# A change to a kernel

A Trainium2 kernel in Tile. Each change is traced through the code before it is run; then its result is given, and at the end why.

## The inputs

From the reference program:

~~~python
D_MODEL = 1024
BATCH = 1
SEQ = 1024
DEPTH = 2
CHUNK = 64
HG_HEADS = 4
HG_DK = 128
HG_W = HG_HEADS * HG_DK
RET_HEADS = 4
RET_DK = 128
RET_DV = 256
RET_QK = RET_HEADS * RET_DK
RET_V = RET_HEADS * RET_DV
ML_HEADS = 4
ML_DK = 128
ML_DV = 256
ML_QK = ML_HEADS * ML_DK
ML_V = ML_HEADS * ML_DV
CONV_W = 4
D_FF = 4 * D_MODEL
EPS = 1e-6
GATE_CAP = 15.0
ROPE_BASE = 10000.0
N_EVEN = (DEPTH + 1) // 2
N_ODD = DEPTH // 2
EVEN_IN = 4 * HG_W + 2 * RET_QK + 2 * RET_V
EVEN_OUT = HG_W + RET_V
ODD_IN = 2 * ML_QK + 2 * ML_V + 2 * ML_HEADS
kernel_name = 'hybrid_hgrn2_retnet_mlstm'
_drawn_inputs = setup_inputs
def setup_inputs(seed: int = 0) -> dict:
    key = jax.random.key(seed)
    ks = jax.random.split(key, 16)
    f32 = jnp.float32
    def nrm(k, shape, fan_in):
        return jax.random.normal(k, shape, f32) * fan_in ** -0.5
    x = jax.random.normal(ks[0], (BATCH, SEQ, D_MODEL), f32)
    norm_g = 1.0 + 0.05 * jax.random.normal(ks[1], (DEPTH, 4, D_MODEL), f32)
    hg_lower_bound = 0.5 * jax.random.normal(ks[2], (DEPTH + 1, HG_W), f32)
    ev_w_in = nrm(ks[3], (N_EVEN, D_MODEL, EVEN_IN), D_MODEL)
    ev_hg_norm_g = 1.0 + 0.05 * jax.random.normal(ks[4], (N_EVEN, HG_DK), f32)
    ev_ret_norm_g = 1.0 + 0.05 * jax.random.normal(ks[5], (N_EVEN, RET_DV), f32)
    ev_w_out = nrm(ks[6], (N_EVEN, EVEN_OUT, D_MODEL), EVEN_OUT)
    od_w_in = nrm(ks[7], (N_ODD, D_MODEL, ODD_IN), D_MODEL)
    od_conv_w = nrm(ks[8], (N_ODD, CONV_W, 2 * ML_QK), CONV_W)
    od_conv_b = 0.02 * jax.random.normal(ks[9], (N_ODD, 2 * ML_QK), f32)
    kg1, kg2 = jax.random.split(ks[10])
    i_bias = 0.1 * jax.random.normal(kg1, (N_ODD, ML_HEADS), f32)
    f_bias = jnp.linspace(3.0, 6.0, ML_HEADS, dtype=f32)[None, :] + 0.1 * jax.random.normal(kg2, (N_ODD, ML_HEADS), f32)
    od_gate_b = jnp.stack([i_bias, f_bias], axis=1)
    od_ml_norm_g = 1.0 + 0.05 * jax.random.normal(ks[11], (N_ODD, ML_DV), f32)
    od_w_out = nrm(ks[12], (N_ODD, ML_V, D_MODEL), ML_V)
    mlp_w1 = nrm(ks[13], (DEPTH, D_MODEL, D_FF), D_MODEL)
    mlp_w2 = nrm(ks[14], (DEPTH, D_FF, D_MODEL), D_FF)
    return {'x': x, 'norm_g': norm_g, 'hg_lower_bound': hg_lower_bound,
            'ev_w_in': ev_w_in, 'ev_hg_norm_g': ev_hg_norm_g, 'ev_ret_norm_g': ev_ret_norm_g,
            'ev_w_out': ev_w_out, 'od_w_in': od_w_in, 'od_conv_w': od_conv_w, 'od_conv_b': od_conv_b,
            'od_gate_b': od_gate_b, 'od_ml_norm_g': od_ml_norm_g, 'od_w_out': od_w_out,
            'mlp_w1': mlp_w1, 'mlp_w2': mlp_w2}
def setup_inputs(seed=0):
    import zlib
    import numpy as np
    out = dict(_drawn_inputs(seed))
    spreads = {}
    factors = {'hg_lower_bound': 3.128, 'od_conv_b': 8.0}
    for name, (base, spread) in spreads.items():
        noise = np.random.default_rng([zlib.crc32(name.encode()), seed]).standard_normal(out[name].shape)
        drawn = base * np.exp(spread * noise) if base else spread * noise
        out[name] = __import__('jax').numpy.asarray(drawn.astype(out[name].dtype))
    for name, factor in factors.items():
        out[name] = (out[name] * factor).astype(out[name].dtype)
    return out
~~~

## The kernel

This version passes the check below. Parts that the changes do not touch are left out, as marked.

~~~python
from contextlib import ExitStack, contextmanager
import concourse.bass as bass
import concourse.tile as tile
from concourse import mybir
from concourse._compat import with_exitstack
F32 = mybir.dt.float32
F32R = mybir.dt.float32r
BF16 = mybir.dt.bfloat16
U8 = mybir.dt.uint8
AF = mybir.ActivationFunctionType
ALU = mybir.AluOpType
PSUM = bass.MemoryType.PSUM
P = 128
SEQ = 1024
D = 1024
NH = 4
HALF = 512
NT = HALF // P
NK = D // P
EPS = 1e-6
GATE_CAP = 15.0
DK_SCALE = 128.0 ** -0.5
ROOT = D ** -0.5
LEVELS = (1, 2, 4, 8, 16, 32, 64)
GAMMA = [1.0 - 2.0 ** (-5.0 - h) for h in range(NH)]
PV_GPRE = 0
PV_LB = 32
PV_HG = 44
PV_RET = 45
PV_ML = 47
PV_CW = 49
PV_CB = 81
PV_N = 89
CS_ID = 0
CS_QD = 128
CS_QDR = 132
CS_KD = 136
CS_N = 140
EV_JOBS = ("ph0", "gh0", "pr0", "gr0", "ph1", "pr1", "gr1", "ph2", "gh2", "ph3", "pr2", "gr2", "pr3", "gr3")
EV_K = (0, 4, 5, 1, 6, 7, 2, 3, 8, 9, 10, 11)
OD_JOBS = ("p0", "g0", "p1", "g1", "p2", "g2", "p3", "g3")
UE = 2 * 8 + 4 * 6 + 12
UO = 2 * 4 + 4 * 4 + 8
class Home:
    def tile(self, *args, **kwargs):
        return self.pool.tile(*args, **kwargs)
class Homes:
    def __init__(self, named, tags, other):
        self.named, self.tags, self.other = named, tags, other
    def tile(self, *args, **kwargs):
        home = self.named if kwargs.get("tag") in self.tags else self.other
        return home.tile(*args, **kwargs)
@with_exitstack
def hybrid_kernel(ctx, tc, x, norm_g, pv_d, cs_d, mk_d, dec_d, cos_d, sin_d, wg_d, gb_d, w_ev, w_od, w_mlp, out):
    nc = tc.nc
    cp = ctx.enter_context(tc.tile_pool(name="cp", bufs=1))
    wp = ctx.enter_context(tc.tile_pool(name="wp", bufs=3))
    sm = ctx.enter_context(tc.tile_pool(name="sm", bufs=4))
    kt, rl, rr, pj, ms, ml, m8, mr, mg, my, mh, pl, pr = (Home() for _ in range(13))
    XT = ("z0", "z1", "x2", "x3")
    rg = Homes(rl, {*XT, "tmp", "a0", "a1", "a2", "a3"}, rr)
    live = {}
    def open_pool(home, name, side, bufs=1, **kind):
        live[name] = tc.tile_pool(name=name, bufs=bufs, side=side, reuse_waits="tile", **kind)
        home.pool = live[name].__enter__()
    def close(*names):
        for n in names:
            live.pop(n).__exit__(None, None, None)
    def open_left(with_kt=True):
        open_pool(rl, "rl", "left")
        if with_kt:
            open_pool(kt, "kt", "left", 28)
    def open_ms():
        open_pool(ms, "ms", "left", 4, space=PSUM)
    def open_right():
        open_pool(rr, "rr", "right")
        open_pool(pj, "pj", "right", 4, space=PSUM)
    def pieces(tags, name, shape=(512,), dtype=F32):
        return [rg.tile([P, *shape], dtype, tag=z, name=f"{name}{z}") for z in tags]
    def joined(tag, name, dtype=F32):
        t = rg.tile([P, 2, HALF], dtype, tag=tag, name=name)
        return t[:, 0], t[:, 1]
    def bank(pool, name):
        return pool.tile([P, 512], F32, tag="bank", name=name)
    pv = cp.tile([P, PV_N], F32, name="pv")
    cs = cp.tile([P, CS_N], F32, name="cs")
    ident = cs[:, CS_ID:CS_ID + P]
    nhalf = cp.tile([P, 1], F32, name="nhalf")
    nc.vector.memset(nhalf, -0.5)
    xs = [[tc.dram_tile([NT, P, D], F32, name=f"xs{s}_{j}") for j in range(2)] for s in range(3)]
    def x_src(s, t):
        return x[t * P:(t + 1) * P, :] if s == 0 else xs[s - 1][t // NT][t % NT]
    def x_dst(s, t):
        return out[t * P:(t + 1) * P, :] if s == 3 else xs[s][t // NT][t % NT]
    def rsq(dst, mean, plus=EPS):
        nc.gpsimd.tensor_scalar(out=dst, in0=mean, scalar1=plus, scalar2=None, op0=ALU.add)
        nc.gpsimd.tensor_tensor(out=dst, in0=dst, in1=nhalf, op=ALU.pow)
    def mean_sq(x, root, acc, junk=None):
        if junk is None:
            junk = sm.tile([P, 512], BF16, tag="junk", bufs=1, name="junk")[:, :x.shape[-1]]
        nc.scalar.activation(out=junk, in_=x, func=AF.Square, scale=root, accum_out=acc)
    def scratch(name):
        t = rg.tile([P, 512], F32, tag="tmp", bufs=2, name=name)
        return t, t.bitcast(BF16)
    raws = []
    MLP_UNITS = [0, 2, 4, 3, 5, 0, 1, 2, 3, 4, 5, *range(6, 60), 60, 63, 61, 62, 60, 63, 61, 62]
    RING = (0, 2, 4)
    kept = {}
    def mixer_raws(w, jobs, n):
        first, second, u = [], [], 0
        for job in jobs:
            m = 4 if job[0] == "g" else 2
# ... lines 113 to 115 left out
            if m == 4:
                kept[n, job] = [[tc.dram_tile([P, 1024], F32, name=f"kw{n}_{job}_{o}{z}") for z in "hl"] for o in range(7)]
                mine = [(F32R, z) for o in RING for z in kept[n, job][o]]
            second += mine
        last = [w[i] for i in range(u, n)]
        return first + last + second + last
    raws += mixer_raws(w_ev, EV_JOBS, UE)
    raws += [w_mlp[u] for u in MLP_UNITS]
    raws += mixer_raws(w_od, OD_JOBS, UO)
    raws += [w_mlp[64 + u] for u in MLP_UNITS]
    NRAW = 4
    loaded, count = [], {"taken": 0, "freed": 0, "given": 0}
    def pump():
        while len(loaded) < min(count["freed"] + NRAW, len(raws)):
            i = len(loaded)
            dtype, src = raws[i] if isinstance(raws[i], tuple) else (F32, raws[i])
            raw = wp.tile([P, 1024], dtype, tag="raw", bufs=NRAW, name=f"raw{i}")
            nc.sync.dma_start(out=raw if dtype == F32 else raw.bitcast(F32), in_=src)
            loaded.append(raw)
    def take_raw():
        pump()
        n = count["taken"]
        count["taken"] += 1
        return loaded[n]
    def free_raw(n=1):
        count["freed"] += n
        pump()
    def split_w(dst, src):
        hi, lo = dst
        nc.scalar.copy(out=hi, in_=src)
        nc.vector.tensor_tensor(out=lo, in0=src, in1=hi.bitcast(F32), op=ALU.subtract)
    def new_pair(i):
        return (wp.tile([P, 1024], F32R, tag="hi", name=f"whi{i}"),
                wp.tile([P, 1024], F32R, tag="lo", name=f"wlo{i}"))
    def std_prep(i):
        raw = take_raw()
        hl = new_pair(i)
        split_w(hl, raw)
        free_raw()
        return hl
    def operands(wide):
        if wide:
            a11, a21, a22, a12 = (take_raw() for _ in range(4))
            t = wp.tile([P, 1024], F32, tag="ws", bufs=1, name="ws")
        else:
# ... lines 161 to 163 left out
            t = wp.tile([P, 1024], F32, tag="ws", bufs=1, name="ws")[:, 0:512]
        def op(o, x0, x1, f):
            nc.vector.tensor_tensor(out=o, in0=x0, in1=x1, op=f)
# ... lines 167 to 182 left out
    def begun_operands():
        def op(o, x0, x1, f):
            nc.vector.tensor_tensor(out=o, in0=x0, in1=x1, op=f)
        def blocks():
            r1, r2 = take_raw(), take_raw()
            t = wp.tile([P, 1024], F32, tag="ws", bufs=1, name="ws")[:, 0:512]
            a11, a12, a21, a22 = r1[:, 0:512], r1[:, 512:1024], r2[:, 0:512], r2[:, 512:1024]
            op(t, a21, a22, ALU.add)
            return t, a11, a12, a21, a22
        for p in range(2):
            raw = take_raw()
            t = wp.tile([P, 1024], F32, tag="ws", bufs=1, name="ws")[:, 0:512]
# ... lines 195 to 210 left out
        def elements():
            if begun:
                yield from begun_operands()
            for p in range(begun, n):
                yield from operands(False)
        gen = elements()
        total = 7 * n - 2 * begun
        def prep(j):
            def run(i):
                hl = new_pair(i)
                for e in range(min(2, total - 2 * j)):
                    c = slice(e * 512, (e + 1) * 512)
                    split_w((hl[0][:, c], hl[1][:, c]), next(gen))
                if 2 * j + 2 >= total:
                    next(gen, None)
                return hl
            return run
# ... lines 228 to 231 left out
            def run(i):
                hl = new_pair(i)
                if o == 0:
                    gen.append(operands(True))
                split_w(hl, next(gen[0]))
                if o == 6:
                    next(gen[0], None)
                if keep:
                    for d, z in zip(keep[o], hl):
                        nc.sync.dma_start(out=d, in_=z.bitcast(F32))
                return hl
            return run
        return [prep(o) for o in range(7)]
    held = {}
    def kept_preps(keep):
        def prep(o):
            def run(i):
                if o in RING:
                    held[i] = 2
                    return take_raw(), take_raw()
                hl = new_pair(i)
                for d, z in zip(keep[o], hl):
                    nc.sync.dma_start(out=z.bitcast(F32), in_=d)
                return hl
            return run
        return [prep(o) for o in range(7)]
    def mixer_plan(jobs, n, outs):
        units = []
        for prep in (group_preps, kept_preps):
            for job in jobs:
                units += prep(kept[n, job]) if job[0] == "g" else pair_preps(1)
            units += [std_prep] * outs
        return units
    BEGUN = 3
    def mlp_plan():
        units = [std_prep] * BEGUN + pair_preps(16, BEGUN)
        for _ in range(7):
            units += group_preps()
        return units + [std_prep] * 8
    plan = mixer_plan(EV_JOBS, UE, 12) + mlp_plan() + mixer_plan(OD_JOBS, UO, 8) + mlp_plan()
    ready = []
    def take_first():
        for _ in range(2):
            ready.append(plan[len(ready)](len(ready)))
    def next_units(j):
        n = count["given"]
        count["given"] += j
        for i in [i for i in held if i < n]:
            free_raw(held.pop(i))
        while len(ready) < min(n + 3, len(plan)):
            ready.append(plan[len(ready)](len(ready)))
        return ready[n:n + j]
    def next_unit():
        return next_units(1)[0]
    def pair_product(hT, o, acc, hi, lo):
        first = o in (0, 1, 3)
        for k in range(4):
            c = slice(k * P, (k + 1) * P)
            h, l = hT[k][o]
            more = not first
            nc.tensor.matmul(acc, hi[:, c], h, start=first and k == 0, stop=False, skip_group_check=more)
            nc.tensor.matmul(acc, hi[:, c], l, start=False, stop=False, skip_group_check=more)
            nc.tensor.matmul(acc, lo[:, c], h, start=False, stop=k == 3, skip_group_check=more)
    def group_product(hT, o, acc, hi, lo):
        first = o in (0, 1, 3)
        for k, t in [(k, t) for k in range(4) for t in range(2)]:
            w = slice(k * 256, (k + 1) * 256)
            h, l = hT[k][o]
            c = slice(t * P, (t + 1) * P)
            a = acc[:, t]
            nc.tensor.matmul(a, h[:, c], hi[:, w], start=first and k == 0 and t == 0, stop=False, skip_group_check=True)
            nc.tensor.matmul(a, l[:, c], hi[:, w], start=False, stop=False, skip_group_check=True)
            nc.tensor.matmul(a, h[:, c], lo[:, w], start=False, stop=k == 3, skip_group_check=True)
    def add(o, x0, x1):
        nc.vector.tensor_tensor(out=o, in0=x0, in1=x1, op=ALU.add)
    def combine(product, acc, p1, p5, c11, c12, c21, c22, last=AF.Copy):
        X, Y, Z = acc
# ... lines 309 to 322 left out
    FIRST = (ms, ms, pj)
    L, R = slice(0, 256), slice(256, 512)
    def quads(c1, c2):
        return c1[:, L], c1[:, R], c2[:, L], c2[:, R]
    def accs(nm, pools):
        return [bank(z, nm + c) for z, c in zip(pools, "xyz")]
    def proj_pair(hT, nm, blocks, state=None, last=AF.Copy, pools=(pj, pj, pj)):
        state = {"e": 0} if state is None else state
        acc = [z[:, 0:256] for z in accs(nm, pools)]
        def product(o, a):
            e = state["e"]
            state["e"] += 1
            if e % 2 == 0:
                state["w"] = next_unit()
            c = slice((e % 2) * 512, (e % 2 + 1) * 512)
            pair_product(hT, o, a, *(z[:, c] for z in state["w"]))
        p1 = rg.tile([P, 512], F32, tag="p1", bufs=2, name=nm + "p")
        combine(product, acc, p1[:, 0:256], p1[:, 256:512], *blocks, last=last)
    def proj_group(hT, nm, blocks, pools=(pj, pj, pj)):
        acc = [z.rearrange("p (t n) -> p t n", t=2) for z in accs(nm, pools)]
        def part():
            return rg.tile([P, 2, 256], F32, tag="p1", bufs=2, name=nm + "p")
        def product(o, a):
            group_product(hT, o, a, *next_unit())
        combine(product, acc, part(), part(), *blocks)
    def proj_tok(kts, name, joint=1):
        pss = [bank(pj, f"{name}_{t}") for t in range(NT)]
        n = len(kts) // 2
        groups = [[u] for u in range(n - joint)] + [list(range(n - joint, n))]
        for us in groups:
            ws = next_units(len(us))
            for t in range(NT):
                c = slice(t * P, (t + 1) * P)
                for u, (hi, lo) in zip(us, ws):
                    for k in range(2):
                        h, l = kts[2 * u + k]
                        w = slice(k * 512, (k + 1) * 512)
                        nc.tensor.matmul(pss[t], h[:, c], hi[:, w], start=(u == 0 and k == 0), stop=False)
                        nc.tensor.matmul(pss[t], l[:, c], hi[:, w], start=False, stop=False)
                        nc.tensor.matmul(pss[t], h[:, c], lo[:, w], start=False, stop=(u == n - 1 and k == 1))
        return pss
    def split_scaled(ps, gain, name):
        hi = kt.tile([P, HALF], F32R, tag="kt", name=name + "h")
        nc.scalar.activation(out=hi, in_=ps, func=AF.Copy, scale=gain)
        lo = kt.tile([P, HALF], F32R, tag="kt", name=name + "l")
        nc.vector.scalar_tensor_tensor(out=lo, in0=ps, scalar=gain, in1=hi.bitcast(F32),
                                       op0=ALU.mult, op1=ALU.subtract)
        return hi, lo
    rstd = {}
    hTs = {}
    def right_sums(stage):
        b11, b12, t1, t2, b21, t3, b22, t4 = (z[:, c] for z in stage for c in (L, R))
        for o, x0, x1 in ((t1, b12, b11), (t2, b22, t1), (t3, b22, b12), (t4, b21, t2)):
            nc.vector.tensor_tensor(out=o, in0=x0, in1=x1, op=ALU.subtract)
    def right_split(stage, k, p11, tiles):
        def split(dst, src):
            nc.scalar.copy(out=dst[0], in_=src)
            nc.vector.tensor_tensor(out=dst[1], in0=src, in1=dst[0].bitcast(F32), op=ALU.subtract)
        c = slice((k % 2) * 256, (k % 2 + 1) * 256)
        ops = [tuple(z[:, c] for z in p11)]
        split(ops[0], stage[0][:, L])
        for j in range(3):
            pt = tiles(j)
            split(pt, stage[j + 1])
            ops += [tuple(y[:, c] for y in pt) for c in (L, R)]
        return ops
    def load_x(s, half):
        xn = []
        for t in range(NT):
            xt = rg.tile([P, D], F32, tag=f"x{t}", name=f"xn{s}_{half}_{t}")
            nc.sync.dma_start(out=xt, in_=x_src(s, half * NT + t))
            xn.append(xt)
        return xn
    def pre_norm(s, half, xn, staging):
        if s == 0 and half == 0:
            nc.sync.dma_start(out=cs, in_=cs_d)
            nc.sync.dma_start(out=pv, in_=pv_d)
            take_first()
        for t, xt in enumerate(xn):
            if s == 0:
                r = sm.tile([P, 1], F32, tag="rs", name=f"r0_{half}_{t}")
                mean_sq(xt, ROOT, r, scratch(f"j0_{half}_{t}")[1])
                rsq(r, r)
                nc.vector.tensor_scalar_mul(xt, xt, r)
            else:
                nc.scalar.activation(out=xt, in_=xt, func=AF.Copy, scale=rstd[half, t])
        hT = []
        def columns(k):
            return [[xt[:, (k + 4 * j) * P:(k + 4 * j + 1) * P] for xt in xn] for j in range(2)]
        def flip(k, cols):
            ps = bank(ms, f"tp{s}_{half}_{k}")
            for t in range(NT):
                nc.tensor.transpose(out=ps[:, t * P:(t + 1) * P], in_=cols[t], identity=ident)
            return ps, pv[:, PV_GPRE + s * 8 + k:PV_GPRE + s * 8 + k + 1]
        def pair_tile(nm):
            return tuple(kt.tile([P, HALF], F32R, tag="kt", name=f"bT{s}_{half}_{nm}{z}") for z in "hl")
        for k in range(4):
            stage = staging(f"xb{s}_{half}_{k}_", k)
            sa = stage[0]
            b11, b12, t1, t2, b21, t3, b22, t4 = (z[:, c] for z in stage for c in (L, R))
            cols = columns(k)
            ps, g = flip(k, cols[0])
            nc.scalar.activation(out=sa, in_=ps, func=AF.Copy, scale=g)
            ps, g = flip(k + 4, cols[1])
            nc.scalar.activation(out=b21, in_=ps[:, L], func=AF.Copy, scale=g)
            nc.scalar.activation(out=b22, in_=ps[:, R], func=AF.Copy, scale=g)
            right_sums(stage)
            if k % 2 == 0:
                p11 = pair_tile(f"a{k}")
            hT.append(right_split(stage, k, p11, lambda j: pair_tile(f"{'bcd'[j]}{k}")))
        hTs[s, half] = hT
    def load_grow(s):
        g = cp.tile([P, D], F32, tag="grow", name=f"grow{s}")
        row = norm_g[2 * s + 1:2 * s + 2, :]
        nc.sync.dma_start(out=g, in_=row.broadcast_to([P, D]))
        return g
    def post_sq(p, t, n, ss, dst, grow):
        mean_sq(p, ROOT, ss[t][:, n:n + 1])
        if n == 0:
            nc.gpsimd.tensor_scalar(out=ss[t][:, 0:1], in0=ss[t][:, 0:1], scalar1=EPS, scalar2=None, op0=ALU.add)
        nc.vector.tensor_tensor(out=dst, in0=p, in1=grow[:, n * 512:(n + 1) * 512], op=ALU.mult)
    def post_finish(s, half, t, y0, p1, ss, grow, tags=("z0", "z1")):
        y1, junk = scratch("ptmp")
        post_sq(p1, t, 1, ss, y1, grow)
        rs = sm.tile([P, 1], F32, tag="rs", name=f"rs{s}_{half}_{t}")
        rsq(rs, ss[t][:, 1:2], ss[t][:, 0:1])
        xt = rg.tile([P, D], F32, tag=tags[t % len(tags)], name=f"xr{s}_{half}_{t}")
# ... lines 450 to 454 left out
        r = cp.tile([P, 1], F32, tag=f"rstd{half}_{t}", name=f"r{s}_{half}_{t}")
# ... lines 456 to 459 left out
    def post_sums(s, half):
        return [sm.tile([P, 2], F32, tag=f"pss{t}", bufs=2, name=f"pss{s}_{half}_{t}") for t in range(NT)]
    def mixer_out(s, half, yT, nxt, y0_tags, stage_tags):
        grow = load_grow(s)
        ss = post_sums(s, half)
        xn = load_x(*nxt)
        p0 = proj_tok(yT, f"o{s}_{half}_0")
        y0 = pieces(y0_tags, f"y0_{s}_{half}")
        for t in range(NT):
            post_sq(p0[t], t, 0, ss, y0[t], grow)
        pre_norm(*nxt, xn, lambda nm, k: pieces(stage_tags[k % 2], nm))
        p1 = proj_tok(yT, f"o{s}_{half}_1")
        for t in range(NT):
            post_finish(s, half, t, y0[t], p1[t], ss, grow)
    def mixer_last(s, yT):
        grow = load_grow(s)
        ss = post_sums(s, 1)
        p0 = proj_tok(yT, f"o{s}_1_0")
        y0 = pieces(("a0", "a1", "a2", "a3"), f"y0_{s}_1")
        for t in range(NT):
            post_sq(p0[t], t, 0, ss, y0[t], grow)
# ... lines 481 to 484 left out
        for t in range(NT):
            xt = post_finish(s, 1, t, y0[t], p1[t], ss, grow, XT)
            parts = [kt.tile([P, HALF], F32, tag="kt", name=f"xk{s}_{t}_{n}") for n in range(2)]
# ... lines 488 to 493 left out
    def even_begin():
        ev_state["hg"] = rg.tile([P, NH, P], F32, tag="hgs", name="s_hg")
        ev_state["rt"] = rg.tile([P, NH, 256], F32, tag="st", name="s_rt")
        mk = rg.tile([P, 6, P], U8, name="mk")
        mkf = rg.tile([P, D], F32, tag="z0", name="mkf")
        nc.sync.dma_start(out=mkf[:, 0:6 * P], in_=mk_d)
        nc.vector.tensor_copy(out=mk, in_=mkf[:, 0:6 * P].rearrange("p (m t) -> p m t", m=6))
        ev_state["mk"] = mk
        dec = rg.tile([P, NH * P], F32, tag="dec", name="dec")
        nc.sync.dma_start(out=dec, in_=dec_d)
        ev_state["dec"] = dec
    lbt = cp.tile([P, 2, NH], F32, name="lbt")
    def make_lb():
        v = pv[:, PV_LB:PV_LB + 12].rearrange("p (r h) -> p r h", r=3)
        m = sm.tile([P, NH], F32, tag="lb", bufs=2, name="lbm")
        nc.vector.tensor_tensor(out=m, in0=v[:, 0], in1=v[:, 1], op=ALU.max)
        nc.vector.tensor_tensor(out=m, in0=m, in1=v[:, 2], op=ALU.max)
        e = cp.tile([P, 3, NH], F32, name="lbe")
# ... lines 512 to 514 left out
        t = sm.tile([P, NH], F32, tag="lb", bufs=2, name="lbs")
# ... lines 516 to 520 left out
    def transposed_split(y, c0, gain, name):
        ps = bank(ms, name + "p")
        for t in range(NT):
            nc.tensor.transpose(out=ps[:, t * P:(t + 1) * P], in_=y[t // 2][:, t % 2, c0:c0 + P], identity=ident)
        return split_scaled(ps, gain, name)
    gate_tiles = {}
    def gates_tile(half, h):
        if h % 2 == 0:
            gate_tiles["t"] = rg.tile([P, 4, 2, 256], F32, tag=f"y{h // 2}", name=f"gate{half}_{h}")
        t = gate_tiles["t"]
        return [t[:, 2 * (h % 2) + j] for j in range(2)]
    def silu_gate(c, nm, gain=1.0):
        for j in range(2):
            tmp = rg.tile([P, 2, 256], F32, tag="tmp", bufs=2, name=nm + f"sg{j}")
            nc.scalar.activation(out=tmp, in_=c[j], func=AF.Sigmoid)
            nc.vector.scalar_tensor_tensor(out=c[j], in0=c[j], scalar=gain, in1=tmp, op0=ALU.mult, op1=ALU.mult)
    def scan_states(home, nm):
        t = rg.tile([P, 257], F32, tag="sc", bufs=1, name=nm + "sc")[:, :home.shape[1]]
        return [home, t, home, t, home]
    def hg_chain(half, h, hT):
        nm = f"hg{half}_{h}"
        mk = ev_state["mk"]
        if h % 2 == 0:
            qp, ks = joined("x0", nm + "qk")
            tt, st = joined("x1", nm + "ts")
            ktm, = pieces(("a0",), nm + "kt")
        else:
            qp, ks, tt, st, ktm = pieces(("a1", "a2", "a3", "a4", "a5"), nm + "c")
        st = st.rearrange("p (c t) -> p c t", c=NT)
        proj_pair(hT, nm + "p", quads(tt, qp), pools=FIRST if h == 0 else (pj, pj, pj))
# ... lines 551 to 585 left out
        for m in LEVELS:
# ... lines 587 to 595 left out
            nc.vector.tensor_tensor(out=s_end, in0=s_end, in1=f_end, op=ALU.mult)
        ps = bank(ms, nm + "kt")
        for c in range(NT):
            nc.tensor.transpose(out=ps[:, c * P:(c + 1) * P], in_=ks[:, c * P:(c + 1) * P], identity=ident)
        nc.scalar.copy(out=ktm, in_=ps)
        return qp, tt, st, ktm
    def hg_values(half, h, hT):
        nm = f"hv{half}_{h}"
        v = pieces(("a6", "a7"), nm + "v", (2, 256))
        g = pieces((("a8", "a9"), ("a10", "a11"))[h // 2], nm + "g", (2, 256))
        proj_group(hT, nm, (*v, *g))
        silu_gate(g, nm)
        return v, g
    def hg_scan(half, h, chain, v, g):
        nm = f"hg{half}_{h}"
# ... lines 611 to 614 left out
        for c in range(NT):
            pb = bank(ms, nm + f"o{c}")
            o, u = pb[:, 0:P], pb[:, P:2 * P]
            ss = sm.tile([P, 1], F32, tag="hss", name=nm + f"ss{c}")
            rs = sm.tile([P, 1], F32, tag="hrs", name=nm + f"rs{c}")
# ... lines 620 to 637 left out
    def rope(c, cos, sin):
        tmp = rg.tile([P, HALF], F32, tag="tmp", bufs=2, name="rtmp")
        nc.vector.tensor_tensor(out=tmp[64:128], in0=c[0:64], in1=sin[0:64], op=ALU.mult)
        nc.vector.tensor_tensor(out=tmp[0:64], in0=c[64:128], in1=sin[64:128], op=ALU.mult)
        nc.vector.tensor_tensor(out=c, in0=c, in1=cos, op=ALU.mult)
        nc.vector.tensor_tensor(out=c, in0=c, in1=tmp, op=ALU.add)
    def rt_keys(half, h, hT, cos, sin):
        nm = f"rt{half}_{h}"
# ... lines 646 to 649 left out
        rope(rq, cos, sin)
        ps = bank(ms, nm + "kt")
        for c in range(NT):
            nc.tensor.transpose(out=ps[:, c * P:(c + 1) * P], in_=rk[:, c * P:(c + 1) * P], identity=ident)
# ... lines 654 to 662 left out
    def rt_values(half, h, hT):
        nm = f"rv{half}_{h}"
        v = pieces((("a12", "a13"), ("a14", "a15"))[h % 2], nm + "v", (2, 256))
        g = gates_tile(half, h)
        proj_group(hT, nm, (*v, *g))
        silu_gate(g, nm, cs[:, CS_QD + h:CS_QD + h + 1])
        return v, g
    def rt_scan(half, h, keys, v, g):
        nm = f"rt{half}_{h}"
# ... lines 672 to 674 left out
        for c in range(NT):
# ... lines 676 to 678 left out
            ss = sm.tile([P, 1], F32, tag="hss", name=nm + f"ss{c}")
            rs = sm.tile([P, 1], F32, tag="hrs", name=nm + f"rs{c}")
# ... lines 681 to 696 left out
    def even(half, nxt):
# ... lines 698 to 702 left out
        def flush():
            for kind, h, g in done:
                if kind == "h":
                    yT[h] = transposed_split(g, (h % 2) * P, pv[:, PV_HG:PV_HG + 1], f"hy{half}_{h}")
                else:
                    for j in range(2):
                        yT[4 + 2 * h + j] = transposed_split(g, j * P, pv[:, PV_RET + j:PV_RET + j + 1], f"ry{half}_{h}_{j}")
            done.clear()
# ... lines 711 to 731 left out
        if nxt:
            mixer_out(0, half, yT, nxt, ("a1", "a2", "a3", "a4"),
                      (("a0", "a5", "a6", "a7"), ("a12", "a13", "a14", "a15")))
        else:
            mixer_last(0, yT)
    ml_state = {}
    def odd_begin():
        s_ml = rg.tile([P, NH, 257], F32, tag="st", name="s_ml")
        tails = rg.tile([P, 8, 3], F32, name="tails")
        nc.vector.memset(tails, 0.0)
        wg, = pieces(("a7",), "wg")
        wg = wg[:, 0:64]
        nc.sync.dma_start(out=wg, in_=wg_d)
        gb = cp.tile([P, 8], F32, name="gb")
        nc.sync.dma_start(out=gb, in_=gb_d.broadcast_to([P, 8]))
        wh = cp.tile([P, 2, 64], F32R, name="wh")
# ... lines 748 to 750 left out
    def ml_gates(half, hT):
        hi, lo = ml_state["wg"]
        ps = bank(ms, f"gate{half}")
        for o, kh, n in ((0, 0, 0), (1, 0, 1), (0, 0, 1), (3, 1, 0), (5, 1, 1)):
            for k in range(4):
# ... lines 756 to 759 left out
                nc.tensor.matmul(a, hi[:, c], l, start=False, stop=False, skip_group_check=True)
                nc.tensor.matmul(a, lo[:, c], h, start=False, stop=kh == 1 and k == 3, skip_group_check=True)
        z, = pieces(("a7",), f"gz{half}")
        nc.scalar.copy(out=z[0:8], in_=ps[0:8])
        ps = bank(ms, f"gt{half}")
        for c in range(NT):
            nc.tensor.transpose(out=ps[:, c * 8:(c + 1) * 8], in_=z[0:8, c * P:(c + 1) * P], identity=ident[0:8, 0:8])
        g = rg.tile([P, NT, 8], F32, tag="gates", name=f"gates{half}")
# ... lines 768 to 774 left out
        nc.vector.reciprocal(out=f, in_=f)
        d1, = pieces(("a6",), f"dz{half}")
        nc.gpsimd.memset(d1, 0.0)
        return g, d1
    def conv_silu(xb, u, dst, scale, half):
        tails = ml_state["t"]
        nc.scalar.copy(out=xb[:, 0:3], in_=tails[:, u, :])
        nc.scalar.copy(out=tails[:, u, :], in_=xb[:, HALF:HALF + 3])
        w = [pv[:, PV_CW + u * 4 + j:PV_CW + u * 4 + j + 1] for j in range(4)]
        a = rg.tile([P, HALF], F32, tag="tmp", bufs=2, name=f"cacc{half}_{u}")
        nc.vector.tensor_scalar(out=a, in0=xb[:, 0:HALF], scalar1=w[0], scalar2=pv[:, PV_CB + u:PV_CB + u + 1],
                                op0=ALU.mult, op1=ALU.add)
        for j in (1, 2, 3):
            nc.vector.scalar_tensor_tensor(out=a, in0=xb[:, j:j + HALF], scalar=w[j], in1=a, op0=ALU.mult, op1=ALU.add)
        nc.scalar.activation(out=dst, in_=a, func=AF.Sigmoid)
        if scale is None:
# ... lines 791 to 793 left out
    def ml_keys(half, h, hT, gates, d1):
        nm = f"ml{half}_{h}"
        k, q = joined(("x0", "z0")[h % 2], nm + "kq")
        qe, st = joined(("x1", "z1")[h % 2], nm + "es")
        ktm, = pieces((("a0",), ("a1",))[h % 2], nm + "kt")
        fz, de = pieces(("a2", "a3"), nm + "d")
        def chunks(z):
            return z.rearrange("p (c t) -> p c t", c=NT)
        xk, xq = pieces(("a4", "a5"), nm + "xb", (HALF + 3,))
        proj_pair(hT, nm + "p", quads(xk[:, 3:], xq[:, 3:]), pools=FIRST if h == 0 else (pj, pj, pj))
        kd = rg.tile([P, NT], F32, tag=f"mkd{h % 2}", name=nm + "kd")
        tot = rg.tile([P, NT], F32, tag=f"mtot{h % 2}", name=nm + "tot")
# ... lines 806 to 820 left out
        conv_silu(xq, h, q, None, half)
        ps = bank(ms, nm + "kt")
        for c in range(NT):
            nc.tensor.transpose(out=ps[:, c * P:(c + 1) * P], in_=k[:, c * P:(c + 1) * P], identity=ident)
# ... lines 825 to 834 left out
    def ml_values(half, h, hT):
        nm = f"mv{half}_{h}"
        v = pieces((("a12", "a13"), ("a14", "a15"))[h % 2], nm + "v", (2, 257))
        g = gates_tile(half, h)
        for j in range(2):
            nc.vector.memset(v[j][:, :, 256:257], 1.0)
        proj_group(hT, nm, (*[z[:, :, 0:256] for z in v], *g))
        for j in range(2):
            nc.scalar.activation(out=g[j], in_=g[j], func=AF.Sigmoid)
        return v, g
    def ml_scan(half, h, keys, v, g):
        nm = f"ml{half}_{h}"
# ... lines 847 to 849 left out
        for c in range(NT):
            ss = sm.tile([P, 1], F32, tag="hss", name=nm + f"ss{c}")
            least = sm.tile([P, 1], F32, tag="hrr", name=nm + f"le{c}")
            rs = sm.tile([P, 1], F32, tag="hrs", name=nm + f"rs{c}")
# ... lines 854 to 874 left out
    def odd(half, nxt):
# ... lines 876 to 878 left out
        def flush():
            for h, g in done:
                for j in range(2):
                    yT.append(transposed_split(g, j * P, pv[:, PV_ML + j:PV_ML + j + 1], f"my{half}_{h}_{j}"))
            done.clear()
# ... lines 884 to 891 left out
        if nxt:
            mixer_out(2, half, yT, nxt, ("a2", "a3", "a4", "a5"), (("a6", "a7", "a8", "a9"), ("a10", "a11", "a0", "a1")))
        else:
            mixer_last(2, yT)
    NQ = 4
    PLACES = (("R0", "L3", "L0", "R1", "L4", "L1", "L2"), ("L3", "R0", "L0", "L4", "L1", "R1", "L2"))
    def split_wide(dst, src):
        for j in range(2):
            c = slice(2 * j, 2 * j + 2)
            nc.scalar.copy(out=dst[0][:, c], in_=src[j])
            nc.vector.tensor_tensor(out=dst[1][:, c], in0=src[j], in1=dst[0][:, c].bitcast(F32), op=ALU.subtract)
    def op_pair(place, nm):
        home = mr if place[0] == "R" else ml
        return [home.tile([P, 4, HALF], F32R, tag=place + z, name=f"{nm}{place}{z}") for z in "hl"]
    RING_ORDER = (4, 6, 7, 2, 1, 5, 0, 3)
    def ring(j, nm):
        j = RING_ORDER[(j - 9) % 8] if j > 8 else j
        return (m8 if j == 8 else mg).tile([P, 2, HALF], F32, tag=f"r{j}", name=nm)
    def flip_bank(s, half, cols, k):
        ps = bank(ms, f"tp{s}_{half}_{k}")
        for t in range(NT):
            nc.tensor.transpose(out=ps[:, t * P:(t + 1) * P], in_=cols(t, k), identity=ident)
        return ps, pv[:, PV_GPRE + s * 8 + k:PV_GPRE + s * 8 + k + 1]
    def wide_flip(s, half, cols):
        r = [ring(j, f"xT{s}_{half}_{j}") for j in range(4)]
        for k in range(NK):
            ps, g = flip_bank(s, half, cols, k)
            nc.scalar.activation(out=r[k // 2][:, k % 2], in_=ps, func=AF.Copy, scale=g)
        return r
    def wide_put(ops, s, o, src):
        if o not in ops:
            ops[o] = op_pair(PLACES[0][o], f"bT{s}_")
        split_wide(ops[o], src)
    def wide_first(s):
        open_pool(mr, "mr", "right")
        open_pool(mg, "mg", "right")
        open_pool(m8, "m8", "right")
        xn = []
        for t in range(NT):
            xt = rg.tile([P, D], F32, tag=XT[t], name=f"xw{s}_{t}")
            nc.sync.dma_start(out=xt, in_=x_src(s, t))
            nc.scalar.activation(out=xt, in_=xt, func=AF.Copy, scale=rstd[0, t])
            xn.append(xt)
        r = wide_flip(s, 0, lambda t, k: xn[t][:, k * P:(k + 1) * P])
        ops = {}
        wide_put(ops, s, 0, r[0:2])
        wide_put(ops, s, 3, r[2:4])
        return ops, r
    def wide_second(s, b11, cols):
        t1, b22 = ([ring(j + i, f"xs{s}_{j}_{i}") for i in range(2)] for j in (4, 6))
        for k in range(NK):
            ps, g = flip_bank(s, 1, cols, k)
            r = (t1, b22)[k // 4][k % 4 // 2][:, k % 2]
            if k < 4:
                nc.vector.scalar_tensor_tensor(out=r, in0=ps, scalar=g, in1=b11[k // 2][:, k % 2],
                                               op0=ALU.mult, op1=ALU.subtract)
            else:
                nc.scalar.activation(out=r, in_=ps, func=AF.Copy, scale=g)
        return t1, b22
    def wide_rest(s, ops, b11, b21, t, b22):
        def sub(o, x0, x1):
            for j in range(2):
                nc.vector.tensor_tensor(out=o[j], in0=x0[j], in1=x1[j], op=ALU.subtract)
        wide_put(ops, s, 1, t)
        wide_put(ops, s, 5, b22)
        sub(t, b22, t)
        wide_put(ops, s, 2, t)
        sub(b11, t, b11)
        wide_put(ops, s, 4, b11)
        sub(b21, b21, t)
        wide_put(ops, s, 6, b21)
    def wide_pairs(s, ops, r0, xn, hid):
        w = {"e": 0}
        def product(o, acc):
            if w["e"] % 2 == 0:
                w["u"] = next_unit()
            hi, lo = (z[:, (w["e"] % 2) * 512:(w["e"] % 2 + 1) * 512] for z in w["u"])
            w["e"] += 1
            first = o in (0, 1, 3)
            for k in range(4):
                c = slice(k * P, (k + 1) * P)
                h, l = (z[:, k] for z in ops[o])
                more = not first
                nc.tensor.matmul(acc, hi[:, c], h, start=first and k == 0, stop=False, skip_group_check=more)
                nc.tensor.matmul(acc, hi[:, c], l, start=False, stop=False, skip_group_check=more)
                nc.tensor.matmul(acc, lo[:, c], h, start=False, stop=k == 3, skip_group_check=more)
        def acc(i, z):
            j = 2 * ((i + (z == "z" and i >= BEGUN)) % 3) + (z != "x")
            return (pl if j < 4 else pr).tile([P, HALF], F32, tag=f"a{j}", name=f"m{s}_{i}{z}")
        def blocks(i):
            t4 = [ring(8 + 4 * i + j, f"m{s}_{i}h{j}") if i + j else t8 for j in range(4)]
            return t4, [z[:, j] for z in t4 for j in range(2)]
        t8 = ring(8, f"m{s}_0h0")
        c11 = [t8[:, 0]] + [m8.tile([P, HALF], F32, tag=f"c{i}", name=f"m{s}_{i}c") for i in range(1, BEGUN)]
        begun = []
        for i in range(BEGUN):
            X, Z = acc(i, "x"), acc(i, "z")
            product(0, X)
            product(3, Z)
            nc.scalar.copy(out=c11[i], in_=X)
            add(c11[i], Z, c11[i])
            begun.append(X)
        second = wide_second(s, r0[0:2], lambda t, k: xn[t][k // 4][:, k % 4 * P:(k % 4 + 1) * P])
        close("kt", "rl")
        open_pool(ml, "ml", "left")
        for o in sorted((1, 2, 4, 5, 6), key=lambda o: PLACES[0][o]):
            ops[o] = op_pair(PLACES[0][o], f"bT{s}_")
        wide_rest(s, ops, r0[0:2], r0[2:4], *second)
        first = blocks(0)
        Ys = [acc(i, "y") for i in range(BEGUN)]
        for i in (1, 2, 0):
            product(1, Ys[i])
        for i in range(4 * NQ):
            q, p = divmod(i, 4)
            t4, (b11, t1, t2, b21, t3, b22, tt, b12) = blocks(i) if i else first
            if i < BEGUN:
                X, Y = begun[i], Ys[i]
                nc.scalar.copy(out=b22, in_=Y)
                product(5, Y)
                product(2, X)
                nc.scalar.copy(out=b12, in_=X)
                add(b12, Y, b12)
                product(4, X)
                add(b22, X, b22)
                product(6, X)
                nc.scalar.activation(out=b21, in_=X, func=AF.Relu)
                nc.vector.scalar_tensor_tensor(out=b11, in0=c11[i], scalar=0.0, in1=c11[i], op0=ALU.max, op1=ALU.mult)
            else:
                combine(product, (acc(i, "x"), acc(i, "y"), acc(i, "z")), b11, b22, b11, b12, b21, b22, last=AF.Relu)
            for b in (b12,) if i < BEGUN else (b11, b12):
                nc.vector.scalar_tensor_tensor(out=b, in0=b, scalar=0.0, in1=b, op0=ALU.max, op1=ALU.mult)
            nc.scalar.activation(out=b22, in_=b22, func=AF.Relu)
            nc.scalar.activation(out=b22, in_=b22, func=AF.Square)
            nc.scalar.activation(out=b21, in_=b21, func=AF.Square)
            for o, x0, x1 in ((t1, b12, b11), (t2, b22, t1), (t3, b22, b12), (tt, b21, t2)):
                nc.vector.tensor_tensor(out=o, in0=x0, in1=x1, op=ALU.subtract)
            for j in range(4):
                n = 2 if j < 3 or q == NQ - 1 else 1
                nc.gpsimd.dma_start(out=hid[q][2 * j:2 * j + n, :, p].rearrange("o p n -> p o n"), in_=t4[j][:, 0:n])
    def wide_group(ops, nm, Y, n, fresh, after):
        X, V, Z = ((pl if j < 2 else pr).tile([P, 4, 256], F32, tag=f"w{j}", name=nm + c)
                   for c, j in (("x", 0 if n else 3), ("v", 1), ("z", 2)))
        c11, c12, c21, c22 = (Y[j][:, :, n * 512 + i * 256:n * 512 + (i + 1) * 256]
                              for i, j in ((0, 0), (0, 1), (1, 0), (1, 1)))
        def product(o, acc):
            hi, lo = next_unit()
            first = o in (0, 1, 3)
            for k in range(4):
                w = slice(k * 256, (k + 1) * 256)
                h, l = (z[:, k] for z in ops[o])
                for t in range(4):
                    c = slice(t * P, (t + 1) * P)
                    a = acc[:, t]
                    nc.tensor.matmul(a, h[:, c], hi[:, w], start=first and k == 0 and t % 2 == 0, stop=False,
                                     skip_group_check=True)
                    nc.tensor.matmul(a, l[:, c], hi[:, w], start=False, stop=False, skip_group_check=True)
                    nc.tensor.matmul(a, h[:, c], lo[:, w], start=False, stop=k == 3, skip_group_check=True)
        def onto(c, acc, new):
            if fresh and new:
                nc.scalar.copy(out=c, in_=acc)
            else:
                add(c, acc, c)
            after()
        product(0, X)
        onto(c11, X, True)
        product(1, V)
        onto(c22, V, True)
        product(2, X)
        onto(c12, X, True)
        product(3, Z)
        onto(c11, Z, False)
        product(4, X)
        onto(c22, X, False)
        product(5, V)
        onto(c12, V, False)
        product(6, X)
        onto(c21, X, True)
    def plain_half(b1, b2, nm, half, y, by_tile):
        home = (pl, pr)[half]
        for i in range(2):
            acc = home.tile([P, 4, 256], F32, tag=f"w{2 * half + i}", name=nm + f"a{i}")
            def part(t, u, hi, lo):
                c = slice(t * P, (t + 1) * P)
                for k in range(4):
                    w = slice(k * 256, (k + 1) * 256)
                    h, l = (z[:, k] for z in (b1, b2)[u])
                    a = acc[:, t]
                    nc.tensor.matmul(a, h[:, c], hi[:, w], start=u == 0 and k == 0 and t % 2 == 0, stop=False,
                                     skip_group_check=True)
                    nc.tensor.matmul(a, l[:, c], hi[:, w], start=False, stop=False, skip_group_check=True)
                    nc.tensor.matmul(a, h[:, c], lo[:, w], start=False, stop=u == 1 and k == 3, skip_group_check=True)
                if u == 1:
                    z = y[:, t, 512 + i * 256:512 + (i + 1) * 256]
                    add(z, acc[:, t], z)
            if by_tile and i == 1:
                units = next_units(2)
                for t in range(NT):
                    for u in range(2):
                        part(t, u, *units[u])
            else:
                for u in range(2):
                    unit = next_unit()
                    for t in range(NT):
                        part(t, u, *unit)
    hids = [[tc.dram_tile([8, P, 4, HALF], F32, name=f"hid{l}_{q}") for q in range(NQ)] for l in range(2)]
    def mlp(s, begun, xn):
        hid = hids[s // 2]
        open_pool(pl, "pl", "left", space=PSUM)
        open_pool(ms, "ms", "right", 2, space=PSUM)
        open_pool(pr, "pr", "right", space=PSUM)
        wide_pairs(s, *begun, xn, hid)
        grow = load_grow(s)
        close("pr", "ms", "pl", "m8", "mg")
        open_pool(pl, "pl", "left", space=PSUM)
        open_pool(pr, "pr", "right", space=PSUM)
        open_pool(my, "my", "right")
        open_pool(mh, "mh", "right", 2)
        Y = [my.tile([P, 4, D], F32, tag=f"y{j}", name=f"ya{s}_{j}") for j in range(2)]
        def load_op(q, o, place, nm):
            src = []
            for j in range(2):
                z = mh.tile([P, 2, HALF], F32, tag="hin", name=f"{nm}{j}")
                nc.sync.dma_start(out=z, in_=hid[q][o][:, 2 * j:2 * j + 2])
                src.append(z)
            op = op_pair(place, nm)
            split_wide(op, src)
            return op
        def loads(q):
            for o in range(7):
                chunks.setdefault(q, {})[o] = load_op(q, o, PLACES[1][o], f"h{s}_{q}_{o}")
                yield
            yield
        def extra():
            yield
            chunks["b12"] = load_op(NQ - 1, 7, PLACES[1][1], f"h{s}_b")
            while True:
                yield
        chunks = {}
        for _ in loads(0):
            pass
        for q in range(NQ):
            for n in range(2 if q < NQ - 1 else 1):
                todo = loads(q + 1) if n else extra() if q == NQ - 1 else iter([None] * 7)
                wide_group(chunks[q], f"p{s}_{q}_{n}", Y, n, q == 0, lambda: next(todo))
        b11, b21, b22, b12 = *(chunks[NQ - 1][o] for o in (0, 3, 5)), chunks["b12"]
        ss = [sm.tile([P, 2, NT], F32, tag="pm", bufs=2, name=f"pm{s}_{half}") for half in range(2)]
        def square(half, t, n):
            c = slice(n * 512, (n + 1) * 512)
            y = Y[half][:, t, c]
            mean_sq(y, ROOT, ss[half][:, n, t:t + 1])
            nc.vector.tensor_tensor(out=y, in0=y, in1=grow[:, c], op=ALU.mult)
        for half in range(2):
            for t in range(NT):
                square(half, t, 0)
            nc.gpsimd.tensor_scalar(out=ss[half][:, 0], in0=ss[half][:, 0], scalar1=EPS, scalar2=None, op0=ALU.add)
        def post(half):
            xs = []
            for t in range(NT):
                xs.append(rg.tile([P, D], F32, tag=XT[t], name=f"xr{s}_{half}_{t}"))
                nc.sync.dma_start(out=xs[t], in_=x_src(s, half * NT + t))
            for t in range(NT):
                square(half, t, 1)
                rs = sm.tile([P, 1], F32, tag="rs", name=f"rs{s}_{half}_{t}")
                rsq(rs, ss[half][:, 1, t:t + 1], ss[half][:, 0, t:t + 1])
                y = Y[half][:, t]
                nc.vector.scalar_tensor_tensor(out=xs[t], in0=y, scalar=rs, in1=xs[t], op0=ALU.mult, op1=ALU.add)
                nc.sync.dma_start(out=x_dst(s, half * NT + t), in_=xs[t])
                if s < 3:
                    r = cp.tile([P, 1], F32, tag=f"rstd{half}_{t}", name=f"r{s}_{half}_{t}")
                    mean_sq(xs[t], ROOT, r, y)
                    rsq(r, r)
                    rstd[half, t] = r
            return xs
        plain_half(b11, b21, f"p{s}_l0", 0, Y[0], False)
        close("mh", "ml", "pl")
        open_left(s < 3)
        xs = post(0)
        if s < 3:
            open_ms()
            pre_norm(s + 1, 0, xs, lambda nm, k: pieces(["a0", "a1", "a2", "a3"], nm))
        plain_half(b12, b22, f"p{s}_l1", 1, Y[1], s == 3)
        post(1)
        close("my", "mr", "pr")
    open_left()
    open_ms()
    open_right()
    pre_norm(0, 0, load_x(0, 0), lambda nm, k: pieces([f"a{4 * (k % 2) + j}" for j in range(4)], nm))
    make_lb()
    even_begin()
    even(0, (0, 1))
    even(1, None)
    open_right()
    odd_begin()
    odd(0, (2, 1))
    odd(1, None)
    close("rl")
def _ch(np, w, c0):
    return w[:, c0:c0 + P].reshape(-1, P, P).transpose(1, 0, 2).reshape(P, -1)
def _blocks(np, n1, n2):
    return np.stack([w[a:a + 512].reshape(4, P, 256).transpose(1, 0, 2).reshape(P, 1024)
                     for w, a in ((n1, 0), (n2, 0), (n2, 512), (n1, 512))])
def _tok(np, cols):
    k = cols.shape[0] // 256
    return cols.reshape(k, 2, P, 512).transpose(0, 2, 1, 3).reshape(k, P, 1024)
def _pack(np, x, norm_g, hg_lower_bound, ev_w_in, ev_hg_norm_g, ev_ret_norm_g, ev_w_out,
          od_w_in, od_conv_w, od_conv_b, od_gate_b, od_ml_norm_g, od_w_out, mlp_w1, mlp_w2):
    f32 = np.float32
    we = ev_w_in[0]
    units = []
    for job in EV_JOBS:
        h = int(job[-1])
        if job[0] == "p":
            a, b = (512, 0) if job[1] == "h" else (2560, 2048)
            units += [_ch(np, we, a + h * P)[None], _ch(np, we, b + h * P)[None]]
        else:
            a, b = (1024 + h * P, 1536 + h * P) if job[1] == "h" else (3072 + h * 256, 4096 + h * 256)
            units.append(_blocks(np, we[:, a:a + 256], we[:, b:b + 256]))
    wo = ev_w_out[0].reshape(12, P, D)[list(EV_K)].reshape(1536, D)
    for n in range(2):
        units.append(_tok(np, wo[:, n * 512:(n + 1) * 512]))
    w_ev = np.concatenate(units, axis=0)
    wd = od_w_in[0]
    units = []
    for job in OD_JOBS:
        h = int(job[-1])
        if job[0] == "p":
            units += [_ch(np, wd, 512 + h * P)[None], _ch(np, wd, h * P)[None]]
        else:
            a, b = 1024 + h * 256, 2048 + h * 256
            units.append(_blocks(np, wd[:, a:a + 256], wd[:, b:b + 256]))
    for n in range(2):
        units.append(_tok(np, od_w_out[0][:, n * 512:(n + 1) * 512]))
    w_od = np.concatenate(units, axis=0)
    units = []
    for l in range(2):
        units += [_ch(np, mlp_w1[l], (q * 8 + u) * P)[None] for q in range(4) for p in range(4) for u in (p, p + 4)]
        for q in range(4):
            w2 = mlp_w2[l][q * 1024:(q + 1) * 1024]
            for n in (0, 512):
                units.append(_blocks(np, w2[:, n:n + 256], w2[:, n + 256:n + 512]))
    w_mlp = np.concatenate(units, axis=0)
    wg = wd[:, 3072:3080].reshape(8, P, 8).transpose(1, 0, 2).reshape(P, 64)
    pv = np.concatenate(
        [norm_g[l, j].reshape(8, P).T for l in range(2) for j in (0, 2)]
        + [hg_lower_bound.reshape(12, P).T, ev_hg_norm_g[0].reshape(1, P).T, ev_ret_norm_g[0].reshape(2, P).T,
           od_ml_norm_g[0].reshape(2, P).T, od_conv_w[0].reshape(4, 8, P).transpose(2, 1, 0).reshape(P, 32),
           od_conv_b[0].reshape(8, P).T], axis=1)
    idx = np.arange(P)
    s, t = idx[:, None], idx[None, :]
    gam = np.array(GAMMA, np.float64)
    dec = np.concatenate([np.where(t >= s, gam[h] ** -(s + 1.0) * DK_SCALE, 0.0) for h in range(NH)], axis=1)
    qd = gam[None, :] ** (idx[:, None] + 1.0)
    kd = gam[None, :] ** (P - 1.0 - idx[:, None]) * DK_SCALE
    cs = np.concatenate([np.eye(P), qd, qd / 16.0, kd], axis=1).astype(f32)
    mk = [np.eye(P, dtype=bool)]
    for m in LEVELS[:5]:
        mk.append((s // (2 * m) == t // (2 * m)) & (s % (2 * m) < m) & (t % (2 * m) >= m))
    mk = np.concatenate(mk, axis=1).astype(f32)
    inv = (10000.0 ** (-np.arange(64, dtype=f32) / f32(64))).astype(f32)
    ang = (np.arange(SEQ, dtype=f32)[:, None] * inv[None, :]).astype(f32)
    cos = np.cos(ang.astype(np.float64)).astype(f32).T
    sin = np.sin(ang.astype(np.float64)).astype(f32).T
    cos = np.concatenate([cos, cos], axis=0).reshape(P, 2, HALF).transpose(1, 0, 2)
    sin = np.concatenate([sin, -sin], axis=0).reshape(P, 2, HALF).transpose(1, 0, 2)
    return {"x": x[0], "norm_g": norm_g.reshape(8, D), "pv": pv, "cs": cs, "mk": mk, "dec": dec.astype(f32), "cos": cos, "sin": sin,
            "wg": wg, "gb": od_gate_b[0].reshape(1, 8),
            "w_ev": w_ev, "w_od": w_od, "w_mlp": w_mlp}
def kernel(**inputs):
    import numpy as _np
    import concourse.bacc as _bacc
    from concourse.bass_utils import run_bass_kernel_spmd as _run
    packed = _pack(_np, **{n: _np.asarray(a) for n, a in inputs.items()})
    nc = _bacc.Bacc("TRN2", target_bir_lowering=False, num_devices=1)
    arrays, args = {}, []
    for name, a in packed.items():
        a = _np.ascontiguousarray(a)
        arrays[f"in_{name}_dram"] = a
        args.append(nc.dram_tensor(f"in_{name}_dram", a.shape, mybir.dt.from_np(a.dtype), kind="ExternalInput").ap())
    o = nc.dram_tensor("out_0_dram", (SEQ, D), F32, kind="ExternalOutput").ap()
    args.append(o)
    with tile.TileContext(nc, schedule_with_timeline_sim=True) as tc:
        hybrid_kernel(tc, *args)
    r = _run(nc, [arrays], core_ids=[0])
    return r.results[0]["out_0_dram"].reshape(1, SEQ, D)
~~~

## The check

Each version is built for the chip and then run in the instruction-level simulator with its race detector on. The run must end, and the outputs must be finite and agree with the reference within bounds. A version can fail by a data race, a semaphore race, a deadlock, NaN or inf, wrong values, a read of memory that it has not written, or a refusal by the build. The simulator fills memory that was never written with NaN and refuses most reads of bytes that still belong to an earlier tile. Tile gives a tile its slot at its first write; tiles of one tag take their slots in the order in which the code first writes them, while other ready work may be reordered; a deadlock over slots is found when the kernel is built. The race detector takes semaphore waits and drains, with what follows from them, as order. Queue order serves between TensorE's matmuls and transposes, except in the row-tile case below; on another engine it does not order a compute instruction's write after an earlier compute instruction's read, whatever the distance. It also counts as data races, when nothing orders them, two engines on one PSUM bank and 32-partition quadrant, reads included; two matmuls from different row tiles of one tiling mode into one bank and quadrant; and two Pool instructions in which different Q7 cores both read or both write the same 16 partitions, the cores being counted from each operand's start partition. A wait on an engine's compute instruction covers its earlier compute instructions. Most reads of SBUF or PSUM bytes last written under another tensor's name are refused, padding included.

## Change 1, to the kernel above

~~~diff
--- before.py
+++ after.py
@@ -1080,9 +1080,9 @@
                                      skip_group_check=True)
                     nc.tensor.matmul(a, l[:, c], hi[:, w], start=False, stop=False, skip_group_check=True)
                     nc.tensor.matmul(a, h[:, c], lo[:, w], start=False, stop=u == 1 and k == 3, skip_group_check=True)
-                if u == 1:
-                    z = y[:, t, 512 + i * 256:512 + (i + 1) * 256]
-                    add(z, acc[:, t], z)
+                if u == 1 and t % 2:
+                    z = y[:, t - 1:t + 1, 512 + i * 256:512 + (i + 1) * 256]
+                    add(z, acc[:, t - 1:t + 1], z)
             if by_tile and i == 1:
                 units = next_units(2)
                 for t in range(NT):
@@ -1168,7 +1168,8 @@
         xs = post(0)
         if s < 3:
             open_ms()
-            pre_norm(s + 1, 0, xs, lambda nm, k: pieces(["a0", "a1", "a2", "a3"], nm))
+            second = [kt.tile([P, 512], F32, tag="kt", name=f"xb{s}_{j}") for j in range(4)]
+            pre_norm(s + 1, 0, xs, lambda nm, k: second if k == 1 else pieces(["a0", "a1", "a2", "a3"], nm))
         plain_half(b12, b22, f"p{s}_l1", 1, Y[1], s == 3)
         post(1)
         close("my", "mr", "pr")
~~~

### Trace

1. The diff, hunk by hunk.
 - `plain_half`: the add under `u == 1` moves to odd `t` and covers two token tiles: `acc[:, t - 1:t + 1]` (PSUM tags `w0`..`w3`) into `y[:, t - 1:t + 1, 512 + i * 256:...]` (SBUF).
 - `mlp`, under `s < 3`: four new `[P, 512]` F32 tiles named `xb{s}_{j}`, tag `kt`, pool `kt` (28 slots). The staging lambda returns them for `k == 1` and otherwise still draws `a0`..`a3`.

2. The wide add: which banks and shapes? `acc` is `[P, 4, 256]` F32, 4096 bytes per partition, two 2 KiB banks. Tiles t = 0,1 fill the first bank and t = 2,3 the second. At t = 1 the slice is 0:2, at t = 3 it is 2:4. All three operands are `[P, 2, 256]`; y's middle step is 1024 elements and stays within its own `[P, 4, D]` row. There is one PSUM input, one SBUF input and an SBUF output on VectorE, which the Trainium skill's page "PSUM — Partial Sum Buffer" permits (it bars two PSUM tensor inputs). Every column 512..1023 of y is still added once: i = 0,1 times t-pairs 0 and 2.

3. Is any sum read before it is finished? Without `by_tile`, u = 0 runs t = 0..3, then u = 1 runs t = 0, 1, add, 2, 3, add. Tile 0's last product, `stop=u == 1 and k == 3`, precedes t = 1, so both are complete at the add. With `by_tile and i == 1` (s = 3, half 1) the order is t0u0, t0u1, t1u0, t1u1, add. Here u still equals 1 at the odd t, so the condition fires.

4. Could the missing early add upset accumulation? `start` is set at u = 0, k = 0, even t only. It clears the whole bank's bits, as the Trainium skill's PSUM page states, before t = 0's first product. Tile 1's first product then finds clear bits in its own columns and overwrites. In `by_tile` order no further start reaches that bank before t = 1 ends. The removed add at even t was a reader only, and no later line depended on it until `square(half, t, 1)` in `post`, which follows both adds of each pair in code. The bank now has one reader after its matmuls; Tile's tracking orders that pair across engines.

5. The second hunk runs for which calls? Only s < 3 with `pre_norm(s + 1, 0, ...)`, hence s = 1. `open_left(s < 3)` has just opened a fresh `kt` with 28 slots, so no older tile sits in it.

6. Does 28 + 4 = 32 exceed the slots and lock up? First writes in order:
 - k = 0: `a0` pair and b, c, d pairs, 8 tiles.
 - k = 1: the four staging tiles (12 in all), then b, c, d pairs (18). `p11` is the one from k = 0.
 - k = 2: 8 tiles, total 26.
 - k = 3: 6 tiles, total 32; the last four need returned slots.
 
 The 28 operand tiles stay live until the odd projections. The staging tiles are last read inside `right_split` for k = 1, by `nc.scalar.copy` and the subtraction. Those reads write tiles 13..18 and the second half of `p11`, all of which have slots without waiting. So the four are released with no dependence on k = 2 or 3, and the last four tiles of k = 3 take their places. Live total at the end is exactly 28.

7. Might the 29th tile instead be forced onto slot 0, still held by the `a0` pair? That would lock, since its readers come after k = 3. Slots are given out from a free pool, with a tile released after all its accessors, so a freed staging slot serves. The case leaves no spare slot, however.

8. Who writes the staging bytes before they are read? `sa` is written whole by ScalarE; `b21`, `b22` by ScalarE; `t1`..`t4` by `right_sums`. Together these fill all four `[P, 512]` tiles, each 2 KiB like the other `kt` tiles, so there is no padding. Slots reused by k = 3 are written in full by `split` before any matmul. The F32 staging tiles are never matmul operands; the F32R operands still come from `pair_tile`.

9. The remaining places. `second` is local to `mlp` and does not collide with the one in `wide_pairs`. Tags `a0`..`a3` are still used at k = 0, 2, 3, so `rl` keeps its layout. `kt` does not grow. Later `kt` users in `odd` are partly left out, but they begin from the same 28 live tiles as before.

10. Weighing: no certain fault was found. The riskiest new access is the first write of the last four k = 3 tiles into `kt`; it is closed by `right_split(stage, k, ...)` at k = 1, the staging tiles' last reader, which waits on nothing later. The forecast is that the version passes, with slot exhaustion in `kt` as the remaining risk.

Verdict before the run: it passes the check (chance of passing: 82 in 100).

### Result

The version passed the check. It also gave the right result on a Trainium2 chip.

## Why change 1 passed

A near version deadlocked:

~~~text
DeadlockException: Deadlock detected!
Tile whi288_14608 (needed by I-14610, InstTensorCopy from kernel.py::145) is waiting for a slot of tag 'hi' of pool 'wp' (bufs=3); all of that tag's slots are held by whi285_14298, whi286_14354, whi287_14575.
Tile raw194_14614 (needed by I-14615, InstDMACopy from kernel.py::133) is waiting for a slot of tag 'raw' of pool 'wp' (bufs=4); all of that tag's slots are held by raw190_13918, raw191_14191, raw192_14245, raw193_14612.
Tile grow2_19059 (needed by I-19060, InstDMACopy from kernel.py::437) is waiting for a slot of tag 'grow' of pool 'cp' (bufs=1); all of that tag's slots are held by grow2_16582.
[cut]
~~~

From that version to this one:

~~~diff
--- before.py
+++ after.py
@@ -1169,6 +1169,6 @@
         if s < 3:
             open_ms()
-            pre_norm(s + 1, 0, xs, lambda nm, k: [kt.tile([P, 512], F32, tag="kt", name=nm + str(j)) for j in range(4)]
-                     if k % 2 else pieces(["a0", "a1", "a2", "a3"], nm))
+            second = [kt.tile([P, 512], F32, tag="kt", name=f"xb{s}_{j}") for j in range(4)]
+            pre_norm(s + 1, 0, xs, lambda nm, k: second if k == 1 else pieces(["a0", "a1", "a2", "a3"], nm))
         plain_half(b12, b22, f"p{s}_l1", 1, Y[1], s == 3)
         post(1)
~~~

The tightest place is tag `kt`, with 28 slots in the pool. `pre_norm` leaves exactly 28 operand tiles there: 8 each for k = 0 and 2, 6 each for k = 1 and 3. All stay live for the projections that follow.

`second if k == 1` puts four staging tiles in at k = 1. Their last readers in `right_split` fill operand tiles that get slots at once, so the four are released before k = 3 needs slots 29 to 32 in first-write order. At k = 3 the sources sit in `a0` to `a3`, so `kt` peaks at 28.

The near version used `kt` for `k % 2`, so at k = 3 too. By count: 22 operands plus 4 staging make 26. `stage[0]` frees after its split, then each pair takes two slots and frees one. At the last `lo`, 27 operands and `stage[3]` hold all 28 slots, and `stage[3]` is released only after that `lo` is written: 29 needed.

The message's printed part names `hi`, `raw` and `grow`, not `kt`. Those are likely followers, since operands that never arrive stop the matmuls that would free `hi`. The 28 slots come from the code; the build's refusal comes from the message.

The trace in hindsight. The forecast was right. Step 6 decided it: it counted 32 first writes against 28 slots and showed that the k = 1 staging tiles return four in time. Step 7's doubt, whether a freed staging slot may serve, is settled by the build and run.

Recounted: 8, 12, 18, 26 and 32 hold, and the live end of 28 holds. 

Step 9 rested partly on left-out lines of `odd`, and step 5's s = 1 on calls of `mlp` that are left out. The wide PSUM add of steps 2 to 4 passed in the simulator and gave the right result on the chip.

To carry over. When staging tiles move into a pool that also holds the long-lived results made from them, count the live tiles at the last write of the last round, its source included. Staging in an early round can fit exactly where the same staging in the last round needs one slot too many.
